# A change to a kernel

A Trainium2 kernel in raw Bass. Each change is traced through the code before it is run; then its result is given, and at the end why.

## The inputs

From the reference program:

~~~python
D_MODEL = 2048
BATCH = 1
SEQ = 256
DEPTH = 1
DEC_BATCH = 8
DEC_SEQ = 4
PAST_LEN = 256
PAGE_SIZE = 128
GDN_HEADS = 8
GDN_DK = 128
GDN_DV = 128
GDN_CONV = 4
GDN_CHUNK = 64
GDN_QK_W = GDN_HEADS * GDN_DK
GDN_V_W = GDN_HEADS * GDN_DV
DSA_HEADS = 8
DSA_KV_HEADS = 2
DSA_HEAD_DIM = 128
IDX_HEADS = 8
IDX_DIM = 64
IDX_SCALE = IDX_HEADS ** -0.5 * IDX_DIM ** -0.5
DSA_TOPK = 256
Q_BLOCK = 128
ROPE_THETA = 500000.0
ROPE_FRACTION = 4
D_FF = 5632
FFN_CONV = 3
NORM_EPS = 1e-6
kernel_name = "hybrid_gdn_dsa_convffn_decode_step"
~~~

The reference program's inputs, by name, type and shape:

~~~text
x_prompt: float32 [1, 256, 2048]
x_sample: float32 [8, 4, 2048]
c_prompt: float32 [1, 2048]
c_sample: float32 [8, 2048]
cache_k: float32 [1, 20, 128, 2, 128]
cache_v: float32 [1, 20, 128, 2, 128]
cache_idx_k: float32 [1, 20, 128, 64]
page_table: int32 [8, 2]
state_gdn: float32 [1, 8, 8, 128, 128]
state_gdn_conv: float32 [1, 8, 3, 3072]
state_ffn_conv: float32 [1, 8, 2, 11264]
w_ada: float32 [1, 2048, 12288]
b_ada: float32 [1, 12288]
g_norm1: float32 [1, 2048]
w_in: float32 [1, 2048, 10328]
w_gdn_conv: float32 [1, 4, 3072]
a_log: float32 [1, 8]
dt_bias: float32 [1, 8]
g_gdn_norm: float32 [1, 128]
w_gdn_out: float32 [1, 1024, 2048]
w_dsa_out: float32 [1, 1024, 2048]
w_o: float32 [1, 2048, 2048]
g_norm2: float32 [1, 2048]
w_up: float32 [1, 2048, 11264]
w_ffn_conv: float32 [1, 3, 11264]
b_ffn_conv: float32 [1, 11264]
w_down: float32 [1, 5632, 2048]
g_final: float32 [2048]
~~~

## The kernel

This version passes the check below. Parts that the changes do not touch are left out, as marked.

~~~python
from contextlib import ExitStack
import numpy as np
import concourse.bass as bass
from concourse import mybir
P = 128
D_MODEL, SEQ, DB, TS = 2048, 256, 8, 4
PAGE, PAST, NPOOL = 128, 256, 20
H, DK, CONV = 8, 128, 4
QH, KV, HD = 8, 2, 128
IH, ID = 8, 64
D_FF, FCONV = 5632, 3
ROPE_THETA, EPS = 500000.0, 1e-6
NS = DB * TS
N = SEQ + NS
NC = 1 + DB
NCP = NC + NC % 2
KT = D_MODEL // P
KS, CT = 4, 2
SLOT = KS * CT * P
RAW, RAW_A = 8, 4
RING, RING_A = 4, 2
QKV_T, Z_T, DSA_T = 3 * H, H, 16
FT = D_FF // P
FC = 4
NCH = FT // FC
HB = 4
LV = 7
L_S = PAST + TS
TOPK_P, TOPK_S = min(256, SEQ // 4), min(256, L_S // 4)
IDX_SCALE = IH ** -0.5 * ID ** -0.5
NEG_MASK, NEG_TAKEN, BIG = -2.0e38, -3.0e38, 1.0e30
HI_S = (CONV - 1) * DB
HI_F = (FCONV - 1) * DB
V_BADA = 0
V_G1 = V_BADA + 6 * KT
V_G2 = V_G1 + KT
V_GF = V_G2 + KT
V_WC = V_GF + KT
V_WF = V_WC + CONV * QKV_T
V_BF = V_WF + FCONV * 2 * FT
V_GN = V_BF + 2 * FT
V_ALL = V_GN + 1
PHASES = [("ada1", 2 * KT // CT * (KT // KS)), ("small", KT // KS), ("qkv", QKV_T // CT * (KT // KS)), ("z", Z_T // CT * (KT // KS)),
# ... lines 44 to 46 left out
BASE = {}
_b = 0
for _n, _c in PHASES:
    BASE[_n] = _b
    _b += _c
NSLOTS = _b
SUPERS = ((0, 4), (4, 4), (8, 3))
# ... lines 54 to 60 left out
def ffn_slots():
    per, up_of = 4 * (KT // KS) + KT // CT, (0, KT // KS, 2 * (KT // KS) + KT // CT, 3 * (KT // KS) + KT // CT)
    out = []
    for first, count in SUPERS:
        for c in range(first, first + count):
            for q in range(4):
                at = BASE["ffn"] + (q * (KT // KS) if c == 0 else per * c - KT // CT + up_of[q])
                out += [at + k for k in range(KT // KS)]
        for m in range(KT // CT):
            for c in range(first, first + count):
                out.append(BASE["last"] + m if c == NCH - 1 else BASE["ffn"] + per * c + 3 * KT // CT + m)
    return out
# ... lines 73 to 125 left out
CONST_SIZE = {"ident": P, "ones": P, "incl": P, "lev": LV * P, "smask": 4 * NS, "maskb": DB * NS,
              "bcol": DB, "rope": 4 * N, "rotm": 2 * P, "causal": 2 * SEQ, "causal_s": L_S,
              "sel": H, "fold": NCP, "eps": 1, "one": 1}
def decoder_step(nc, A, O):
    f32, f32r, i32 = mybir.dt.float32, mybir.dt.float32r, mybir.dt.int32
    ALU, ACT, AX = mybir.AluOpType, mybir.ActivationFunctionType, mybir.AxisListType
    ds = bass.ds
    ctx = ExitStack()
    with ctx:
        base0 = ((nc.sbuf_base + 31) // 32) * 32
        class Place:
            def __init__(self, at):
                self.at = at
            def take(self, name, shape, dt=f32):
                size = 4 * int(np.prod(shape[1:]))
                t = nc.alloc_sbuf_tensor_at(name, shape, dt, offset=self.at)
                self.at += (size + 31) // 32 * 32
                return t
# ... lines 144 to 158 left out
        ada = fixed.take("ada", [P, 6 * KT, NC])
        cact = fixed.take("cact", [P, KT, 2, NCP], f32r)
        ptab = fixed.take("ptab", [1, DB * (PAST // PAGE)], i32)
        heads_v = fixed.take("heads_v", [H, 2])
        cond_t = Place(fixed.at).take("cond_t", [2 * NCP, CT * P])
        rsb = fixed.take("rsb", [P, N])
        h_hi = fixed.take("h_hi", [P, KT, N], f32r)
        h_lo = fixed.take("h_lo", [P, KT, N], f32r)
        rest_a = Place(fixed.at).take("rest_a", [P, RAW_A, KS, CT * P], f32r)
        raw_a = fixed.take("raw_a", [P, RAW_A, KS, CT * P])
        hi_a = fixed.take("hi_a", [P, RING_A, KS, CT * P], f32r)
        ring_at = fixed.at
        hi_b = fixed.take("hi_b", [P, RING - RING_A, KS, CT * P], f32r)
        rest_b = Place(fixed.at).take("rest_b", [P, RAW - RAW_A, KS, CT * P], f32r)
        raw_b = fixed.take("raw_b", [P, RAW - RAW_A, KS, CT * P])
        raw = [raw_a[:, r, :, :] for r in range(RAW_A)] + [raw_b[:, r, :, :] for r in range(RAW - RAW_A)]
        rest = [rest_a[:, r, :, :] for r in range(RAW_A)] + [rest_b[:, r, :, :] for r in range(RAW - RAW_A)]
        w_hi = [hi_a[:, q, :, :] for q in range(RING_A)] + [hi_b[:, q, :, :] for q in range(RING - RING_A)]
        rest_at = fixed.at
        pl = Place(rest_at)
# ... lines 179 to 199 left out
        sm_t = ip.take("sm_t", [H, 2, N])
        assert ip.at <= qkv_at
        np_ = Place(qkv_at)
        sq = np_.take("sq", [P, 2, N])
        ht = np_.take("ht", [P, HB, N])
        hf = np_.take("hf", [P, HB, N])
        amul = np_.take("amul", [P, KT, NC])
        c_f = np_.take("c_f", [P, KT, NCP])
        gp = Place(ring_at)
        gc_t = gp.take("gc_t", [P, 3, H])
# ... lines 210 to 242 left out
        o_b = gq.take("o_b", [P, N])
        assert gp.at <= rest_at
        dp = Place(ring_at)
        v_c = dp.take("v_c", [P, DB, PAST // PAGE, KV * HD])
# ... lines 247 to 249 left out
        kt_c = dq_.take("kt_c", [P, DB, KV, L_S])
        assert dq_.at <= dsa_at
        dr = Place(dp.at)
        sc_p = dr.take("sc_p", [P, 2, SEQ])
# ... lines 254 to 259 left out
        vtok_s = dr.take("vtok_s", [P, KV * HD])
        assert dr.at <= rest_at, (dr.at, rest_at)
        dt_ = Place(tail_at)
        iqm = dt_.take("iqm", [P, IH, DB // 2, NS])
# ... lines 264 to 269 left out
        bias_p = dw.take("bias_p", [P, P + SEQ])
        assert dw.at <= tail_at
        du = Place(dsa_at + 12 * N * 4)
        dt2 = Place(tail_at)
        rtmp = dt2.take("rtmp", [P, N])
        q_m = dt2.take("q_m", [P, DB, NS])
        p_tm = dt2.take("p_tm", [P, 2, DB, NS])
        assert dt2.at <= tail_at + 4 * 4 * DB * NS + 4 * 2 * L_S
        q_r = du.take("q_r", [P, N])
        s_p = du.take("s_p", [P, P + SEQ])
        s_s = du.take("s_s", [NS, L_S])
        stat = du.take("stat", [P, 4, 3])
        assert du.at <= dsa_at + DSA_T * N * 4
        p_t = dt_.take("p_t", [P, 3, P])
        pn = dt_.take("pn", [NS, NS])
# ... lines 285 to 303 left out
        for q_ in (pl, gq, dt_, mp, fp, fh):
            assert q_.at <= nc.sbuf_usable_end, (q_.at, nc.sbuf_usable_end)
        bank = [ctx.enter_context(nc.psum_tensor(f"bank{i}", [P, 512], f32)) for i in range(8)]
        def sem(name):
            return ctx.enter_context(nc.semaphore(name))
        raw_in = [sem(f"raw_in{i}") for i in range(RAW)]
        raw_free = [sem(f"raw_free{i}") for i in range(RAW)]
        hi_ready = sem("hi_ready")
        lo_ready, lo_dve = sem("lo_ready"), sem("lo_dve")
        ring_free = sem("ring_free")
        cond_cp = sem("cond_cp")
        cond_done = sem("cond_done")
# ... lines 316 to 324 left out
        G = {n: sem("gdn_" + n) for n in (
            "sq ssq rowm bc nrm br qk gram kt e d t1 t1t x xs dt t kss ra rt rs u us kend qkd sa S1 ks ssm rb sb o "
            "sin spout ssout dve").split()}
        X = {n: sem("dsa_" + n) for n in (
# ... lines 329 to 336 left out
        gbase = {}
        for name, groups, sets in (("ada1", 2 * KT // CT, 2), ("small", 1, 1), ("qkv", QKV_T // CT, 2), ("z", Z_T // CT, 2),
                                   ("dsa", DSA_T // CT, 2), ("ada2", 4 * KT // CT, 1),
                                   ("out", 4 * (KT // CT), 4), ("wo", KT // CT, 3),
                                   ("up0", 16, 2), ("dn0", 8, 2), ("up1", 16, 2), ("dn1", 8, 2), ("up2", 12, 2), ("dn2", 8, 2)):
            gbase[name] = list(used)
            for s_ in range(sets):
                used[s_] += (groups - s_ + sets - 1) // sets
        def grp(name, sets, g, i=0, per=0):
            return g % sets, gbase[name][g % sets] + g // sets + i * (per // sets)
        stretches, uses = [], [0] * RAW
        for first, end, size in ((0, BASE["ada2"], RAW), (BASE["ada2"], BASE["out"], RAW_A), (BASE["out"], NSLOTS, RAW)):
            stretches.append((first, end, size, list(uses)))
            for s_ in range(end - first):
                uses[s_ % size] += 1
        def raw_at(name, j, i=0, per=0):
            s_ = BASE[name] + j
            first, _, size, before = next(t for t in stretches if t[0] <= s_ < t[1])
            return (s_ - first) % size, before[(s_ - first) % size] + (s_ - first) // size + i * (per // size)
        def wait_group(eng, name, g, i=0, per=0):
            if name == "out":
                j, per_j = 12 * (g // 4) + (3, 7, 9, 11)[g % 4], 3 * per
            elif name[:2] == "dn":
                k = SUPERS[int(name[2])][1]
                j, per_j = k * g + k - 1, k * per
            else:
                j, per_j = 4 * g + 3, 4 * per
            r, use = raw_at(name, j, i, per_j)
            eng.wait_ge(raw_free[r], use + 2)
        GA, XA = 3, 1
        assert (GA * H + XA * QH) * CT == 4 * KT
        def split_at(name, j, i=0, per=0):
            s_ = BASE[name] + j
            return s_ % (RING_A if BASE["ada2"] <= s_ < BASE["out"] else RING), s_ + i * per
        LO_DVE = BASE["small"] // 2
        block = ctx.enter_context(nc.Block())
        @block.sync
        def _(sp):
            def load(r, use, slot):
                sp.wait_ge(raw_free[r], use + 1)
                sp.dma_start(raw[r].rearrange("p k c -> p (k c)"),
                             A["stream"][ds(slot, 1), :, :].rearrange("s p n -> (s p) n")).then_inc(raw_in[r], 16)
            def load_one(r, use, at):
                sp.wait_ge(raw_free[r], use + 1)
                sp.dma_start(raw[r].rearrange("p k c -> p (k c)"), A["stream"][at, :, :]).then_inc(raw_in[r], 16)
            for n, (first, end, size, before) in enumerate(stretches):
                peel = 0
                if n == 2:
                    for r in range(size):
                        if r == RAW_A:
                            sp.wait_ge(X["end"], QH)
                        load(r, before[r], first + r)
                    peel = 1
                    end = BASE["ffn"]
                loops = (end - first) // size
                with sp.Fori(peel, loops) as i:
                    for r in range(size):
                        load(r, i + before[r], i * size + (first + r))
                for r in range(end - first - loops * size):
                    load(r, before[r] + loops, first + loops * size + r)
            for j, at in enumerate(ffn_slots()):
                r, use = raw_at("ffn", j)
                load_one(r, use, at)
            for part in range(4):
                k0, k1 = part * KT // 4, (part + 1) * KT // 4
                sp.wait_ge(y_ready, k1 // 2)
                sp.dma_start(O["y"][:, k0 * N:k1 * N], x[:, k0:k1, :].rearrange("p k n -> p (k n)")).then_inc(out_done, 16)
            sp.wait_ge(out_done, 16 * (7 + 4))
            sp.wait_ge(G["spout"], 16 * (H + 1))
            sp.wait_ge(G["ssout"], 16 * (H + 1))
        @block.gpsimd
        def _(pool):
            for r in range(RAW):
                pool.sem_inc(raw_free[r], 1)
            pool.sem_inc(ring_free, RING)
            pool.sem_inc(sq_used, 2)
            pool.sem_inc(h_lo_ready, HB)
            def lo(name, j, i=0, per=0):
                r, _ = raw_at(name, j, i, per)
                q, cnt = split_at(name, j, i, per)
                pool.wait_ge(hi_ready, cnt + 1)
                nc.gpsimd.tensor_tensor(rest[r], raw[r], w_hi[q].bitcast(f32), ALU.subtract).then_inc(lo_ready, 1)
            def h_rest(base):
                with pool.Fori(0, KT // HB) as i:
                    for s_ in range(HB):
                        pool.wait_ge(h_hi_ready, i * HB + base + s_ + 1)
                        k = i * HB + s_
                        nc.gpsimd.tensor_tensor(h_lo[:, ds(k, 1), :].rearrange("p k n -> p (k n)"), hf[:, s_, :],
                                                h_hi[:, ds(k, 1), :].rearrange("p k n -> p (k n)").bitcast(f32),
                                                ALU.subtract).then_inc(h_lo_ready, 1)
            def run(name, first, count, per):
                with pool.Fori(0, count // per) as i:
                    for j in range(per):
                        lo(name, first + j, i, per)
            pool.wait_ge(c_ready, 1)
            nc.gpsimd.tensor_tensor(cact[:, :, 1, :], c_f[:, :, :], cact[:, :, 0, :].bitcast(f32), ALU.subtract).then_inc(c_ready, 1)
            with pool.Fori(0, LO_DVE // 4) as i:
                for j in range(0, 8, 2):
                    lo("ada1", j, i, 8)
            for j in range(RING):
                lo("small", j)
            h_rest(0)
            run("qkv", 0, BASE["ada2"] - BASE["qkv"], 8)
            run("ada2", 0, BASE["out"] - BASE["ada2"], 8)
            run("out", 0, BASE["ffn"] - BASE["out"], 8)
            for j in range(RING):
                lo("ffn", j)
            h_rest(KT)
            for j in range(RING, 8):
                lo("ffn", j)
            run("ffn", 8, NSLOTS - BASE["ffn"] - 8, 8)
        @block.scalar
        def _(act):
            A_ = nc.scalar.activation
            act.sem_inc(conv_used, 2)
            for g_ in range(4):
                act.sem_inc(grp_free[g_], 1)
            act.dma_start(c_f[:, :, :].rearrange("p k n -> p (k n)"), A["c"]).then_inc(c_in, 16)
            act.dma_start(consts[:, :], A["consts"]).then_inc(const_in, 16)
            act.dma_start(vec[:, :], A["vec"]).then_inc(const_in, 16)
            act.dma_start(heads_v[:, :], A["heads_v"]).then_inc(const_in, 16)
            act.dma_start(x[:, :, :].rearrange("p k n -> p (k n)"), A["x"]).then_inc(x_in, 16)
            act.dma_start(ptab[:, :], A["ptab"]).then_inc(X["load"], 16)
            def hi(name, j, i=0, per=0):
                r, use = raw_at(name, j, i, per)
                q, cnt = split_at(name, j, i, per)
                act.wait_ge(raw_in[r], use * 16 + 16)
                act.wait_ge(ring_free, cnt + 1 + (RING - RING_A if name == "ada2" else 0))
                A_(w_hi[q], raw[r], ACT.Copy).then_inc(hi_ready, 1)
            act.wait_ge(c_in, 16)
            A_(c_f[:, :, :], c_f[:, :, :], ACT.Silu)
            act.drain()
            A_(cact[:, :, 0, :], c_f[:, :, :], ACT.Copy).then_inc(c_ready, 1)
            def squares_of(n, i, s_, tile_done=None, before=0):
                if tile_done is not None:
                    act.wait_ge(tile_done, i * 2 + (before + s_ + 1))
                act.wait_ge(sq_used, i * 2 + n * KT + s_ + 1)
                A_(sq[:, s_, :], x[:, ds(i * 2 + s_, 1), :].rearrange("p k n -> p (k n)"),
                   ACT.Square).then_inc(sq_ready, 1)
            def rms(n):
                act.wait_ge(ssq_ready, n + 1)
                if n == 0:
                    act.wait_ge(cond_done, KT)
                A_(rsb[:, :], bank[7][:, 0:N], ACT.Ln, bias=eps_c, scale=1.0 / D_MODEL)
                act.drain()
                A_(rsb[:, :], rsb[:, :], ACT.Exp, scale=-0.5).then_inc(rs_ready, 1)
            def h_round(base):
                with act.Fori(0, KT // HB) as i:
                    for s_ in range(HB):
                        act.wait_ge(h_t, i * HB + base + s_ + 1)
                        A_(h_hi[:, ds(i * HB + s_, 1), :].rearrange("p k n -> p (k n)"), hf[:, s_, :],
                           ACT.Copy).then_inc(h_hi_ready, 1)
            with act.Fori(0, KT // 2) as i:
                for s_ in range(2):
                    for j in range(4):
                        hi("ada1", 4 * s_ + j, i, 8)
                    act.wait_ge(x_in, 16)
                    squares_of(0, i, s_)
            act.wait_ge(const_in, 48)
            rms(0)
            for j in range(KT // KS):
                hi("small", j)
            h_round(0)
            act.wait_ge(h_t, KT)
            act.dma_start(cst[:, :, 0:HI_S], A["gdn_hist"].rearrange("p (t n) -> p t n", t=QKV_T)).then_inc(const_in, 16)
            LA = 4
            def silu_tiles(g, i=0, per=0):
                for c in range(CT):
                    n = g * CT + c
                    t = i * (per * CT) + n
                    act.wait_ge(conv_y, t + 1)
                    A_(qkv[:, ds(t, 1), :].rearrange("p k n -> p (k n)"), cy[:, c, :],
                       ACT.Silu).then_inc(conv_used, 1)
            for j in range(LA):
                hi("qkv", j)
            with act.Fori(0, 5) as i:
                for j in range(4):
                    hi("qkv", LA + j, i, 8)
                silu_tiles(0, i, 2)
                for j in range(4):
                    hi("qkv", LA + 4 + j, i, 8)
                silu_tiles(1, i, 2)
            for j in range(4):
                hi("qkv", 40 + LA + j)
            silu_tiles(10)
# ... lines 522 to 534 left out
            def z_tiles(g, i=0, per=0):
                bs, _ = grp("z", 2, g)
                wait_group(act, "z", g, i, per)
                for c in range(CT):
                    t = i * (per * CT) + g * CT + c
                    A_(z[:, ds(t, 1), :].rearrange("p k n -> p (k n)"), bank[2 * bs + c][:, 0:N], ACT.Silu)
                act.drain()
                act.sem_inc(grp_free[bs], 1)
# ... lines 543 to 557 left out
            def g_load(h):
                act.dma_start(st_in[:, :, :].rearrange("p b n -> p (b n)"),
                              A["state"][ds(h, 1), :, :].rearrange("h p n -> (h p) n")).then_inc(G["sin"], 16)
# ... lines 561 to 563 left out
            def squares(hr):
                A_(sqb[:, 0, :], qkv[:, ds(hr, 1), :].rearrange("p k n -> p (k n)"), ACT.Square)
                A_(sqb[:, 1, :], qkv[:, ds(hr + H, 1), :].rearrange("p k n -> p (k n)"), ACT.Square).then_inc(G["sq"], 1)
            def norms(n, m):
                act.wait_ge(G["ssq"], n)
                A_(nrm[:, 0, :], bank[2][:, 0:N], ACT.Ln, bias=eps_c)
                A_(nrm[:, 1, :], bank[3][:, 0:N], ACT.Ln, bias=eps_c)
                if m == 3:
                    A_(nrm[:, 2, :], bank[7][:, 0:N], ACT.Ln, bias=eps_c, scale=1.0 / DK)
                act.drain()
                A_(nrm[:, 0:m, :], nrm[:, 0:m, :], ACT.Exp, scale=-0.5).then_inc(G["nrm"], 1)
                act.wait_ge(G["bc"], n)
                for c in range(3):
                    last = A_(br[:, c, :], bank[4 + c][:, 0:N], ACT.Copy)
                last.then_inc(G["br"], 1)
            squares(0)
            norms(1, 2)
# ... lines 581 to 618 left out
            def gather(b, g):
                pid = act.value_load(ptab[0:1, 2 * b + g:2 * b + g + 1], min_val=0, max_val=NPOOL - 1)
                u = ID * (b % 2)
                act.dma_start(ik_c[u:u + ID, b // 2, PAGE * g:PAGE * (g + 1)],
                              A["cik"][ds(pid, 1), :, :].rearrange("s p n -> (s p) n")).then_inc(X["load"], 16)
                act.dma_start(kt_c[:, b, :, PAGE * g:PAGE * (g + 1)],
                              A["ck"][ds(pid, 1), :, :].rearrange("s p (k n) -> (s p) k n", k=KV)).then_inc(X["load"], 16)
                act.dma_start(v_c[:, b, g, :],
                              A["cv"][ds(pid, 1), :, :].rearrange("s p n -> (s p) n")).then_inc(X["load"], 16)
# ... lines 628 to 639 left out
            for n in range(3 * IH):
# ... lines 641 to 643 left out
                if n < 2 * IH:
                    A_(rel[:, n % 2, 0:SEQ], bank[2 + n % 2][:, 0:SEQ], ACT.Relu).then_inc(X["rel"], 1)
                    gather(n // 2, n % 2)
                else:
                    A_(rel[0:NS, n % 2, :], bank[2 + n % 2][0:NS, 0:L_S], ACT.Relu).then_inc(X["rel"], 1)
            act.wait_ge(X["load"], 16 * (1 + 3 * DB * (PAST // PAGE)))
            sc_ = HD ** -0.5
            def sparse_head(h, last):
                j0 = 4 * GA * H
                hi("ada2", j0 + 1, h, 4 * XA)
# ... lines 654 to 661 left out
                hi("ada2", j0 + 3, h, 4 * XA)
                if not last:
                    hi("ada2", j0 + 4, h, 4 * XA)
            with act.Fori(0, QH - 1) as h:
                sparse_head(h, False)
            sparse_head(QH - 1, True)
            def gate_tiles(which, i, g0):
                bs, _ = grp("out", 4, 4 * g0 + which)
                wait_group(act, "out", 4 * g0 + which, i, 8)
                act.wait_ge(mix_done, i * 2 + g0 + 1)
                for c in range(CT):
                    last = A_(sg[:, which, c, :], bank[2 * bs + c][:, 0:N], ACT.Sigmoid)
                last.then_inc(g_sig, 1)
                act.wait_ge(g_sig, (i * 2 + g0) * 2 + which + 1)
                act.sem_inc(grp_free[bs], 1)
# ... lines 677 to 680 left out
            def out_body(i, hold=0):
                for g0 in range(2):
                    for j in range(4):
                        hi("out", LA + 12 * g0 + j, i, 24)
                    gate_tiles(0, i, g0)
                    for j in range(4, 8):
                        hi("out", LA + 12 * g0 + j, i, 24)
                    gate_tiles(1, i, g0)
                    for j in range(8, 12):
                        hi("out", LA + 12 * g0 + j, i, 24)
# ... lines 691 to 697 left out
            for j in range(LA, 32):
                hi("wo", j)
                if j >= 11 and j % 4 == 3:
                    for s_ in range(2):
                        squares_of(1, (j - 11) // 4, s_, x_done)
# ... lines 703 to 709 left out
            AC = ACT.Copy
            def taps(name, g, y, t, i=0, per=0):
                bs, _ = grp(name, 2, g)
                wait_group(act, name, g, i, per)
                for c in range(CT):
                    A_(y[:, c, 0:SEQ], bank[2 * bs + c][:, 0:SEQ], AC, scale=vec[:, ds(t + (c + V_WF + (FCONV - 1) * 2 * FT), 1)])
                for c in range(CT):
                    A_(fpt[:, ds(t + c, 1), :].rearrange("p k n -> p (k n)"), bank[2 * bs + c][:, SEQ - FCONV + 1:SEQ], AC)
                    last = A_(ftl[:, ds(t + c, 1), :].rearrange("p k n -> p (k n)"), bank[2 * bs + c][:, N - HI_F:N], AC)
                last.then_inc(tap_done, 1)
            def silu_pair(p, t):
                act.wait_ge(y_done, p + 1)
                act.wait_ge(act_done, p + 1)
                for c in range(CT):
                    last = A_(bank[4 + c][:, 0:N], y_g[:, c, :], ACT.Silu, bias=vec[:, ds(t + (c + V_BF), 1)])
                last.then_inc(sil_done, 1)
            def act_round(p, at):
                act.wait_ge(act_done, p + 2)
                for c in range(CT):
                    last = A_(act_hi[:, ds(at + c, 1), :].rearrange("p k n -> p (k n)"), bank[6 + c][:, 0:N], AC)
                last.then_inc(act_hi_done, 1)
            for j in range(LA, 8):
                hi("ffn", j)
# ... lines 733 to 752 left out
                        for j in range(8, 16):
                            hi(f"dn{n}", j, i, 8)
            act.wait_ge(tap_done, 4 * NCH)
            act.dma_start(O["ffn_tail_s"], ftl[:, :, :].rearrange("p t n -> p (t n)")).then_inc(out_done, 16)
            act.dma_start(O["ffn_tail_p"], fpt[:, :, :].rearrange("p t n -> p (t n)")).then_inc(out_done, 16)
            k = SUPERS[-1][1]
            for m in range(KT // CT):
                for j in range(8 if m == 0 else 7 + k * m, min(7 + k * m + k, k * KT // CT)):
                    hi("dn2", j)
                act.wait_ge(down_done, (len(SUPERS) - 1) * (KT // CT) + m + 1)
                for s_ in range(CT):
                    squares_of(2, m, s_)
            rms(2)
        @block.vector
        def _(dve):
            V = nc.vector
            T_, S_, STT, CP = V.tensor_tensor, V.tensor_scalar, V.scalar_tensor_tensor, V.tensor_copy
            row = lambda a: a.rearrange("p k n -> p (k n)")
            def cond_copy(name, g, sets, i=0, per=0):
                wait_group(dve, name, g, i, per)
                CP(cond_t[:, :], bank[2 * (g % sets)][0:2 * NCP, 0:CT * P]).then_inc(cond_cp, 1)
            def cond_bias(name, g, sets, i=0, per=0):
                n0 = g + (2 * KT // CT if name == "ada2" else 0)
                dve.wait_ge(cond_done, i * per + (n0 + 1))
                t = i * (per * CT) + n0 * CT
                T_(ada[:, ds(t, CT), :], bank[2 * (g % sets) + 1][:, 0:CT * NCP].rearrange("p (c n) -> p c n", c=CT)[:, :, 0:NC],
                   vec[:, ds(t + V_BADA, CT)].unsqueeze(2).to_broadcast([P, CT, NC]), ALU.add).then_inc(grp_free[g % sets], 1)
            dve.sem_inc(mix_done, 1)
            def ada1_pair(first, i=0):
                for g in (first, first + 1):
                    for j in (4 * g + 1, 4 * g + 3):
                        r, _ = raw_at("ada1", j, i, 8)
                        q, n = split_at("ada1", j, i, 8)
                        dve.wait_ge(hi_ready, n + 1)
                        T_(rest[r], raw[r], w_hi[q].bitcast(f32), ALU.subtract).then_inc(lo_dve, 1)
                        if j % 4 == 1 and g > 0:
                            cond_bias("ada1", g - 1, 2, i, 2)
                    cond_copy("ada1", g, 2, i, 2)
                    if g == 0:
                        dve.wait_ge(const_in, 48)
            dve.sem_inc(cond_cp, 2)
            ada1_pair(0)
            with dve.Fori(0, KT // CT - 2) as i:
                ada1_pair(2, i)
            ada1_pair(KT - 2)
            cond_bias("ada1", KT - 1, 2)
            dve.wait_ge(x_in, 16)
            dve.drain()
            def scale_shift(n, sub):
                gcol = V_G1 if n == 0 else V_G2
                g_b = vec[:, gcol:gcol + KT].unsqueeze(2).to_broadcast([P, KT, NC])
                STT(amul[:, :, :], ada[:, (3 * sub + 1) * KT:(3 * sub + 2) * KT, :], 1.0, g_b, ALU.add, ALU.mult)
                dve.drain()
                dve.wait_ge(rs_ready, n + 1)
                with dve.Fori(0, KT // HB) as i:
                    for s_ in range(HB):
                        k = i * HB + s_
                        T_(ht[:, s_, :], row(x[:, ds(k, 1), :]), rsb[:, :], ALU.mult)
                    dve.drain()
                    for s_ in range(HB):
                        k = i * HB + s_
                        dve.wait_ge(h_lo_ready, i * HB + n * KT + s_ + 1)
                        am, sh = row(amul[:, ds(k, 1), :]), row(ada[:, ds(k + 3 * sub * KT, 1), :])
                        S_(hf[:, s_, 0:SEQ], ht[:, s_, 0:SEQ], am[:, 0:1], sh[:, 0:1], ALU.mult, ALU.add)
                        T_(ht[:, s_, SEQ:].rearrange("p (t b) -> p t b", b=DB), ht[:, s_, SEQ:].rearrange("p (t b) -> p t b", b=DB),
                           am[:, 1:NC].unsqueeze(1).to_broadcast([P, TS, DB]), ALU.mult)
                    dve.drain()
# ... lines 820 to 829 left out
            def conv(psum, c, src, y, st, tile, tap0, taps, hist, ntile, keep):
# ... lines 831 to 833 left out
                for w_ in range(taps):
# ... lines 835 to 837 left out
                    if w_ == 0:
                        S_(y[:, c, 0:SEQ], sp_, wc, None, ALU.mult)
                        S_(y[:, c, SEQ:], ss_, wc, None, ALU.mult)
                        CP(row(keep[:, ds(tile, 1), :]), src[:, c, SEQ:SEQ + taps - 1])
                    else:
                        STT(y[:, c, 0:SEQ], sp_, wc, y[:, c, 0:SEQ], ALU.mult, ALU.add)
                        last = STT(y[:, c, SEQ:], ss_, wc, y[:, c, SEQ:], ALU.mult, ALU.add)
                    if w_ < taps - 1:
                        dve.drain()
                return last
            bs, _ = grp("small", 1, 0)
            wait_group(dve, "small", 0)
            CP(ikk[:, :], bank[0][:, 0:N])
            CP(sm_a[:, :], bank[1][0:H, 0:N])
# ... lines 852 to 883 left out
            for c in range(2):
                S_(rows[:, 3, c * P:(c + 1) * P], rows[:, 0, c * P:(c + 1) * P], rows[:, 0, (c + 1) * P - 1:(c + 1) * P], None, ALU.subtract)
            T_(rows[:, 3, SEQ:].rearrange("p (t b) -> p t b", b=DB), rows[:, 0, SEQ:].rearrange("p (t b) -> p t b", b=DB),
               rows[:, 0, N - DB:N].unsqueeze(1).to_broadcast([H, TS, DB]), ALU.subtract).then_inc(row_dve, 1)
            with dve.Fori(0, 4) as i:
                for g in range(2):
                    bs, _ = grp("dsa", 2, g)
                    wait_group(dve, "dsa", g, i, 2)
                    for c in range(CT):
                        last = CP(row(dsa[:, ds(i * 4 + 2 * g + c, 1), :]), bank[2 * bs + c][:, 0:N])
                    dve.drain()
                    dve.sem_inc(grp_free[bs], 1)
# ... lines 896 to 900 left out
            def head_rows(hr):
                S_(rows_m[:, :, :], rows[:, 0:3, :], sel[0:H, ds(hr, 1)], None, ALU.mult).then_inc(G["rowm"], 1)
            def head_qk(hr, n):
                dve.wait_ge(G["nrm"], n)
                STT(qk[:, 0, :], row(qkv[:, ds(hr, 1), :]), DK ** -0.5, nrm[:, 0, :], ALU.mult, ALU.mult)
                T_(qk[:, 1, :], row(qkv[:, ds(hr + H, 1), :]), nrm[:, 1, :], ALU.mult).then_inc(G["qk"], 1)
# ... lines 907 to 910 left out
            with dve.Fori(0, H) as h:
                v_h = row(qkv[:, ds(h + 2 * H, 1), :])
                def level_mask(l):
                    T_(bt_p[:, l % 2, :, :], at_p[:, :, :], lev[:, l, :].unsqueeze(1).to_broadcast([P, 2, P]), ALU.mult)
                dve.wait_ge(G["br"], h + 1)
                for c in range(2):
                    S_(e_p[:, c, :], br[:, 0, c * P:(c + 1) * P], gc_t[:, c, ds(h, 1)], 0.0, ALU.subtract, ALU.min)
                S_(e_s[:, :], br[0:NS, 0, SEQ:], gc_t[0:NS, 2, ds(h, 1)], 0.0, ALU.subtract, ALU.min)
                dve.drain()
                dve.sem_inc(G["e"], 1)
# ... lines 921 to 936 left out
                dve.drain()
                T_(tt[:, 0:2, :], ident.unsqueeze(1).to_broadcast([P, 2, P]), tt[:, 0:2, :], ALU.subtract)
                T_(tt_s[:, 0, :], ident[0:NS, 0:NS], tt_s[:, 0, :], ALU.subtract)
                dve.drain()
                dve.sem_inc(G["t1"], 1)
# ... lines 942 to 948 left out
                for l in range(1, LV):
                    if l < LV - 1:
                        level_mask(l + 1)
                    if l == 1:
# ... lines 953 to 956 left out
                        dve.drain()
                        T_(r_ts[:, :], v_h[:, SEQ:], r_ts[:, :], ALU.subtract)
                    if l == 2:
                        T_(r_ts[:, :], r_ts[:, :], br[:, 1, SEQ:], ALU.mult)
# ... lines 961 to 974 left out
                    if l == 5:
                        cond_bias("ada2", 0, 1, h, GA)
                    dve.wait_ge(G["dt"], h * (LV - 1) + l)
                    w_ = 4 if l < LV - 1 else 2
                    tv = tt[:, 0:w_, :].rearrange("p c n -> p (c n)")
                    T_(tv, tv, bank[5][:, 0:w_ * P], ALU.subtract)
                    if l == 1:
                        T_(tt_s[:, 0, :], tt_s[:, 0, :], bank[3][0:NS, 0:NS], ALU.subtract)
                    dve.drain()
                    dve.sem_inc(G["t"], 1)
# ... lines 985 to 992 left out
                dve.drain()
                T_(r_t[:, :], v_h[:, P:2 * P], r_t[:, :], ALU.subtract)
                dve.drain()
                T_(r_t[:, :], r_t[:, :], br[:, 1, P:2 * P], ALU.mult)
                dve.drain()
                dve.sem_inc(G["rb"], 1)
                for m, bk in enumerate((5, 7)):
                    dve.wait_ge(G["ssm"], h * 2 + m + 1)
                    so = st_out[:, 4 * m:4 * m + 4, :].rearrange("p b n -> p (b n)")
                    T_(so, so, bank[bk][:, :], ALU.add)
                cond_bias("ada2", 1, 1, h, GA)
                dve.wait_ge(G["sb"], h + 1)
                CP(o_b[:, 0:SEQ], bank[2][:, 0:SEQ])
# ... lines 1006 to 1062 left out
            def take_eight(r, which):
                for s_, w_, t8 in which:
                    V.max(out=t8, in_=w_ if r else s_)
                dve.drain()
                for s_, w_, t8 in which:
                    V.match_replace(out=w_, in_to_replace=t8, in_values=w_ if r else s_, imm_value=NEG_TAKEN)
                dve.drain()
# ... lines 1070 to 1081 left out
            for r in range(max(IH, TOPK_P // 8)):
                if r < TOPK_P // 8:
                    take_eight(r, sets[0:2])
                if r < IH:
                    accumulate(2 * IH + r)
            T_(sc_s[:, :], sc_s[:, :], causal_s[0:NS, :], ALU.min)
            dve.drain()
            for r in range(TOPK_P // 8):
                take_eight(r, sets[2:3])
            s_, w_, t8 = sets[2]
            V.max(out=t8, in_=w_)
            dve.drain()
# ... lines 1094 to 1110 left out
            def turn_q(hr, n):
                dve.wait_ge(X["rotq"], n)
                T_(rtmp[:, :], bank[2][:, 0:N], rope[:, 1, :], ALU.mult)
                T_(q_r[:, :], row(dsa[:, ds(hr, 1), :]), rope[:, 0, :], ALU.mult)
                dve.drain()
                T_(q_r[:, :], q_r[:, :], rtmp[:, :], ALU.add)
                dve.drain()
                T_(q_m[:, :, :], q_r[:, SEQ:].unsqueeze(1).to_broadcast([P, DB, NS]), maskb, ALU.mult)
                dve.drain()
                dve.sem_inc(X["q"], 1)
            turn_q(0, 1)
            with dve.Fori(0, QH) as h:
# ... lines 1123 to 1157 left out
                dve.drain()
                T_(row(do_lo[:, ds(h, 1), :]), bank[5][:, 0:N], row(do_hi[:, ds(h, 1), :]).bitcast(f32), ALU.subtract)
                dve.drain()
                cond_bias("ada2", GA * H, 1, h, XA)
                dve.sem_inc(X["end"], 1)
            dve.wait_ge(out_done, 16 * 5)
            with dve.Fori(0, 4) as i:
                for g0 in range(2):
                    for which in range(2):
# ... lines 1167 to 1169 left out
                        for c in range(CT):
                            T_(mt[:, c, :] if which == 0 else sg[:, 1, c, :], bank[2 * bs + c][:, 0:N], sg[:, which, c, :], ALU.mult)
                        dve.drain()
                        dve.sem_inc(grp_free[bs], 1)
# ... lines 1174 to 1179 left out
                    for c in range(CT):
                        k = i * 4 + 2 * g0 + c
                        T_(row(mix_lo[:, ds(k, 1), :]), mt[:, c, :], row(mix[:, ds(k, 1), :]).bitcast(f32), ALU.subtract)
                    dve.drain()
                    dve.sem_inc(mix_done, 1)
# ... lines 1185 to 1240 left out
            def up_pair(name, half, first, i):
# ... lines 1242 to 1249 left out
                for c in range(CT):
                    last = STT(bank[6 + c][:, 0:N], y_v[:, c, :], vec[:, ds(t + (c + FT + V_BF), 1)], bank[4 + c][:, 0:N], ALU.add, ALU.mult)
                dve.drain()
                dve.sem_inc(act_done, 1)
                dve.wait_ge(act_hi_done, p + 2)
                for c in range(CT):
                    T_(row(act_lo[:, ds(at + c, 1), :]), bank[6 + c][:, 0:N], row(act_hi[:, ds(at + c, 1), :]).bitcast(f32), ALU.subtract)
                dve.drain()
                dve.sem_inc(act_ready, 1)
            for n, (first, count) in enumerate(SUPERS):
                with dve.Fori(0, count) as i:
                    for half in range(2):
                        up_pair(f"up{n}", half, first, i)
                for m in range(KT // CT):
                    bs, _ = grp(f"dn{n}", 2, m)
                    wait_group(dve, f"dn{n}", m)
                    residual(bs, 2 * m, 5 * KT)
                    dve.sem_inc(grp_free[bs], 1)
                    dve.sem_inc(down_done, 1)
            dve.wait_ge(rs_ready, 3)
            with dve.Fori(0, KT // 2) as i:
                for s_ in range(2):
                    k = i * 2 + s_
                    xt = row(x[:, ds(k, 1), :])
                    last = STT(xt, xt, vec[:, ds(k + V_GF, 1)], rsb[:, :], ALU.mult, ALU.mult)
                dve.drain()
                dve.sem_inc(y_ready, 1)
        @block.tensor
        def _(pe):
            MM = nc.tensor.matmul
            row = lambda a: a.rearrange("p k n -> p (k n)")
            def tr(out, in_, n):
                return nc.tensor.transpose(out, in_, ident[0:n, 0:n])
            def wait_rest(name, j, i, per):
                _, cnt = split_at(name, j, i, per)
                if name != "ada1":
                    pe.wait_ge(lo_ready, cnt + (1 - LO_DVE))
                elif j % 2 == 0:
                    pe.wait_ge(lo_ready, i * (per // 2) + (j // 2 + 1))
                else:
                    pe.wait_ge(lo_dve, i * (per // 2) + (j // 2 + 1))
            def cond(name, g, sets, s_, i=0, per=0):
                j = 4 * g + s_
                if s_ == 0:
                    n0 = g + (2 * KT // CT if name == "ada2" else 0)
                    pe.wait_ge(cond_cp, i * per + (n0 + 3 - sets))
                r, _ = raw_at(name, j, i, 4 * per)
                q, n = split_at(name, j, i, 4 * per)
                out = bank[2 * (g % sets)]
                pe.wait_ge(hi_ready, n + 1)
                for k in range(KS):
                    MM(out[0:2 * NCP, 0:CT * P], cact[:, s_ * KS + k, :, :].rearrange("p m n -> p (m n)"), w_hi[q][:, k, :],
                       start=(s_ == 0 and k == 0), stop=False)
                wait_rest(name, j, i, 4 * per)
                for k in range(KS):
                    last = MM(out[0:NCP, 0:CT * P], cact[:, s_ * KS + k, 0, :], rest[r][:, k, :],
                              start=False, stop=(s_ * KS + k == KT - 1))
                    if k == 0:
                        last.then_inc(ring_free, 1)
                last.then_inc(raw_free[r], 1)
            def turn(name, g, sets, i=0, per=0):
                n0 = g + (2 * KT // CT if name == "ada2" else 0)
                bs, cnt = grp(name, sets, g, i, per)
                pe.wait_ge(cond_cp, i * per + (n0 + 3))
                pe.wait_ge(grp_free[bs], cnt + 1)
                for c in range(CT):
                    last = MM(bank[2 * bs + 1][:, c * NCP:(c + 1) * NCP], cond_t[:, c * P:(c + 1) * P],
                              cv["fold"][0:2 * NCP, :], start=True, stop=True)
                last.then_inc(cond_done, 1)
            def slot(name, j, hi_of, lo_of, banks, first, last_, i=0, per=0):
                r, _ = raw_at(name, j, i, per)
                q, cnt = split_at(name, j, i, per)
                pe.wait_ge(hi_ready, cnt + 1)
                for k in range(KS):
                    for c in range(CT):
                        w_ = w_hi[q][:, k, c * P:(c + 1) * P]
                        MM(banks[c][:, 0:N], w_, hi_of(k), start=(first and k == 0), stop=False)
                        ins = MM(banks[c][:, 0:N], w_, lo_of(k), start=False, stop=False)
                wait_rest(name, j, i, per)
                for k in range(KS):
                    for c in range(CT):
                        ins = MM(banks[c][:, 0:N], rest[r][:, k, c * P:(c + 1) * P], hi_of(k),
                                 start=False, stop=(last_ and k == KS - 1))
                        if k == 0 and c == 0:
                            ins.then_inc(ring_free, 1)
                ins.then_inc(raw_free[r], 1)
            def group(name, sets, g, j0, nslots, hi_t, lo_t, i=0, per_g=0, per_j=0, norm=None, chunk=None):
                bs, cnt = grp(name, sets, g, i, per_g)
                banks = (bank[2 * bs], bank[2 * bs + 1])
                pe.wait_ge(grp_free[bs], cnt + 1)
                for s_ in range(nslots):
                    if norm is not None:
                        pe.wait_ge(h_lo_ready, norm * KT + HB + (s_ + 1) * KS)
                        pe.wait_ge(h_hi_ready, norm * KT + (s_ + 1) * KS)
                    if chunk is not None:
                        pe.wait_ge(act_ready, 2 * (chunk + s_) + 2)
                    slot(name, j0 + s_, lambda k: hi_t(s_ * KS + k), lambda k: lo_t(s_ * KS + k), banks,
                         s_ == 0, s_ == nslots - 1, i, per_j)
            hh, hl = (lambda k: h_hi[:, k, :]), (lambda k: h_lo[:, k, :])
            def norm_part(n, s_, i=0):
                pe.wait_ge(sq_ready, 2 * i + (n * KT + s_ + 1))
                MM(bank[7][:, 0:N], ones, sq[:, s_ % 2, :], start=(s_ == 0), stop=(s_ == KT - 1)).then_inc(sq_used, 1)
            def norm_end(n):
                pe.wait_ge(sq_used, (n + 1) * KT + 2)
                pe.sem_inc(ssq_ready, 1)
            pe.wait_ge(c_ready, 2)
            def ada1_pair(first, i=0):
                for g in (first, first + 1):
                    for s_ in range(KT // KS):
                        cond("ada1", g, 2, s_, i, 2)
                        if s_ == 1 and g > 0:
                            turn("ada1", g - 1, 2, i, 2)
                    if g == 0:
                        pe.wait_ge(const_in, 48)
                    norm_part(0, g, i)
# ... lines 1365 to 1367 left out
            ada1_pair(KT - 2)
            turn("ada1", KT - 1, 2)
            norm_end(0)
            group("small", 1, 0, 0, 4, hh, hl, norm=0)
            with pe.Fori(0, 6) as i:
                for g in range(2):
# ... lines 1374 to 1381 left out
            for g in (DSA_T // CT - 2, DSA_T // CT - 1):
                bs, cnt = grp("dsa", 2, g)
                pe.wait_ge(grp_free[bs], cnt + 2)
            for m, bk in ((0, 2), (3, 3)):
                for c in range(3):
                    w_ = P if c < 2 else NS
                    ins = tr(bank[bk][0:w_, c * H:(c + 1) * H], rows[:, m, c * P:c * P + w_], H)
            ins.then_inc(row_tr, 1)
            def head_sums(n, last_o):
                pe.wait_ge(G["rowm"], n)
                pe.wait_ge(G["sq"], n)
                if last_o:
                    MM(bank[7][:, 0:N], ones, sqb[:, 2, :], start=True, stop=True)
                MM(bank[2][:, 0:N], ones, sqb[:, 0, :], start=True, stop=True)
                MM(bank[3][:, 0:N], ones, sqb[:, 1, :], start=True, stop=True).then_inc(G["ssq"], 1)
                for m in range(3):
                    ins = MM(bank[4 + m][:, 0:N], ones[0:H, :], rows_m[:, m, :], start=True, stop=True)
                ins.then_inc(G["bc"], 1)
            head_sums(1, False)
            with pe.Fori(0, H) as h:
                def fill(n):
                    cond("ada2", n // 4, 1, n % 4, h, GA)
# ... lines 1404 to 1425 left out
                for l in range(1, LV):
                    pe.wait_ge(G["t"], h * LV + l)
                    for c in range(2):
                        if l == 1 and c == 1:
                            MM(bank[4][0:NS, 2 * P:2 * P + NS], bt_s[:, :], tt_s[:, 1, :], start=True, stop=True)
                        ins = MM(bank[4][:, c * P:(c + 1) * P], bt_p[:, l % 2, c, :], tt[:, 2 + c, :], start=True, stop=True)
# ... lines 1432 to 1436 left out
                    for c in range(2):
                        if l == 1 and c == 1:
                            MM(bank[3][0:NS, 0:NS], x_s[:, :], tt_s[:, 0, :], start=True, stop=True)
                        ins = MM(bank[5][:, c * P:(c + 1) * P], x_p[:, c, :], tt[:, c, :], start=True, stop=True)
# ... lines 1441 to 1458 left out
                def sample_states(m):
                    for b in range(4):
                        ins = MM(bank[(5, 7)[m]][:, b * P:(b + 1) * P], kmask[:, 4 * m + b, :], u_s[:, :], start=True, stop=True)
                    ins.then_inc(G["ssm"], 1)
# ... lines 1463 to 1469 left out
                MM(bank[6][:, 0:P], tt[:, 1, :], r_p[:, :], start=True, stop=True).then_inc(G["u"], 1)
                MM(bank[2][:, P:2 * P], st_p[:, :], qdec[:, :], start=True, stop=False)
                pe.wait_ge(G["us"], h * 2 + 2)
                MM(bank[3][:, 0:P], kend[:, 1, :], u_p[:, :], start=True, stop=True)
                MM(bank[2][:, P:2 * P], u_p[:, :], qkd_p[:, 1, :], start=False, stop=True).then_inc(G["sb"], 1)
                head_sums(h + 2, True)
                fill(10)
# ... lines 1477 to 1490 left out
            for c in range(3):
                w_ = P if c < 2 else NS
                ins = tr(bank[6][0:w_, c * IH:(c + 1) * IH], sm_iw[:, c * P:c * P + w_], IH)
            ins.then_inc(X["vt"], 1)
            pe.wait_ge(X["rotd"], len(turned))
            for n in range(3 * IH):
# ... lines 1497 to 1500 left out
                if n < 2 * IH:
                    c = n // IH
                    ins = MM(bank[2 + n % 2][:, 0:SEQ], dsa[pr, 12 + h_ // 2, c * P:(c + 1) * P], ikk[pr, 0:SEQ], start=True, stop=True)
                else:
                    if n == 2 * IH:
                        pe.wait_ge(X["newk"], 1)
# ... lines 1507 to 1511 left out
            with pe.Fori(0, QH) as h:
                def fill(n):
                    cond("ada2", GA * H, 1, n, h, XA)
# ... lines 1515 to 1540 left out
                for g in range(2):
                    for b in range(DB):
                        MM(bank[2][0:NS, 0:P], p_tm[:, g, b, :], v_c[:, b, g, ds(kv * HD, HD)], start=(g == 0 and b == 0), stop=False)
                MM(bank[2][0:NS, 0:P], pn_t[:, :], vtok_s[:, ds(kv * HD, HD)], start=False, stop=True).then_inc(X["o"], 1)
                fill(2)
                fill(3)
# ... lines 1547 to 1594 left out
def slots_of(w, tiles):
    k, c = w.shape
    a = w.reshape(k // (KS * P), KS, P, c // (CT * P), CT * P)
    return a.transpose(3, 0, 2, 1, 4).reshape(c // (CT * P), k // (KS * P), P, SLOT)
def feature_major(a):
    t, f = a.shape
    return np.ascontiguousarray(a.reshape(t, f // P, P).transpose(2, 1, 0))
def columns(v):
    return v.reshape(-1, P).T
def kernel(**inputs):
    import concourse.bacc as bacc
    from concourse.bass_utils import run_bass_kernel_spmd
    I = {k: np.asarray(v) for k, v in inputs.items()}
# ... lines 1608 to 1611 left out
    small = np.concatenate([ik_w, ik_w, pad(a_w, 32), pad(b_w, 32), pad(iw_w, 64)], 1)
# ... lines 1613 to 1634 left out
    A = {
# ... lines 1636 to 1656 left out
    for name, a in A.items():
        a = np.ascontiguousarray(a)
        arrays[f"in_{name}"] = a
        aps[name] = nc.dram_tensor(f"in_{name}", a.shape, mybir.dt.from_np(a.dtype), kind="ExternalInput").ap()
    for name, shape in outs.items():
        oaps[name] = nc.dram_tensor(f"out_{name}", shape, mybir.dt.float32, kind="ExternalOutput").ap()
# ... lines 1663 to 1665 left out
    def tokens(a, tiles):
        return a.reshape(-1, tiles, N).transpose(2, 1, 0).reshape(N, -1)
    def split(a):
        return a[:SEQ], a[SEQ:].reshape(TS, DB, -1).transpose(1, 0, 2)
    def tails(a, n_cols):
        t = a.reshape(P, -1, n_cols)
        return t.transpose(2, 1, 0).reshape(n_cols, -1)
# ... lines 1673 to 1687 left out
~~~

## The check

Each version is built for the chip and then run in the instruction-level simulator with its race detector on. The run must end, and the outputs must be finite and agree with the reference within bounds. A version can fail by a data race, a semaphore race, a deadlock, NaN or inf, wrong values, a read of memory that it has not written, or a refusal by the build. The simulator fills memory that was never written with NaN and refuses most reads of bytes that still belong to an earlier tile.

## Change 1, to the kernel above

~~~diff
--- before.py
+++ after.py
@@ -366,9 +366,15 @@
         GA, XA = 3, 1
         assert (GA * H + XA * QH) * CT == 4 * KT
         def split_at(name, j, i=0, per=0):
+            if name == "ada1":
+                assert j % 4 < 3 and per % 4 == 0
+                k = j // 4 * 3 + j % 4
+                return k % (RING - 1), k + i * (per // 4 * 3)
             s_ = BASE[name] + j
-            return s_ % (RING_A if BASE["ada2"] <= s_ < BASE["out"] else RING), s_ + i * per
-        LO_DVE = BASE["small"] // 2
+            return s_ % (RING_A if BASE["ada2"] <= s_ < BASE["out"] else RING), s_ - WHOLE + i * per
+        WHOLE = BASE["small"] // 4
+        LO_DVE = BASE["small"] // 4
+        assert (BASE["small"] - WHOLE) % RING == 0
         block = ctx.enter_context(nc.Block())
         @block.sync
         def _(sp):
@@ -430,7 +436,7 @@
                         lo(name, first + j, i, per)
             pool.wait_ge(c_ready, 1)
             nc.gpsimd.tensor_tensor(cact[:, :, 1, :], c_f[:, :, :], cact[:, :, 0, :].bitcast(f32), ALU.subtract).then_inc(c_ready, 1)
-            with pool.Fori(0, LO_DVE // 4) as i:
+            with pool.Fori(0, BASE["small"] // 8) as i:
                 for j in range(0, 8, 2):
                     lo("ada1", j, i, 8)
             for j in range(RING):
@@ -461,7 +467,7 @@
                 r, use = raw_at(name, j, i, per)
                 q, cnt = split_at(name, j, i, per)
                 act.wait_ge(raw_in[r], use * 16 + 16)
-                act.wait_ge(ring_free, cnt + 1 + (RING - RING_A if name == "ada2" else 0))
+                act.wait_ge(ring_free, cnt + 1 + {"ada2": RING - RING_A, "ada1": 1}.get(name, 0))
                 A_(w_hi[q], raw[r], ACT.Copy).then_inc(hi_ready, 1)
             act.wait_ge(c_in, 16)
             A_(c_f[:, :, :], c_f[:, :, :], ACT.Silu)
@@ -488,7 +494,7 @@
                            ACT.Copy).then_inc(h_hi_ready, 1)
             with act.Fori(0, KT // 2) as i:
                 for s_ in range(2):
-                    for j in range(4):
+                    for j in range(3):
                         hi("ada1", 4 * s_ + j, i, 8)
                     act.wait_ge(x_in, 16)
                     squares_of(0, i, s_)
@@ -780,13 +786,12 @@
             dve.sem_inc(mix_done, 1)
             def ada1_pair(first, i=0):
                 for g in (first, first + 1):
-                    for j in (4 * g + 1, 4 * g + 3):
-                        r, _ = raw_at("ada1", j, i, 8)
-                        q, n = split_at("ada1", j, i, 8)
-                        dve.wait_ge(hi_ready, n + 1)
-                        T_(rest[r], raw[r], w_hi[q].bitcast(f32), ALU.subtract).then_inc(lo_dve, 1)
-                        if j % 4 == 1 and g > 0:
-                            cond_bias("ada1", g - 1, 2, i, 2)
+                    r, _ = raw_at("ada1", 4 * g + 1, i, 8)
+                    q, n = split_at("ada1", 4 * g + 1, i, 8)
+                    dve.wait_ge(hi_ready, n + 1)
+                    T_(rest[r], raw[r], w_hi[q].bitcast(f32), ALU.subtract).then_inc(lo_dve, 1)
+                    if g > 0:
+                        cond_bias("ada1", g - 1, 2, i, 2)
                     cond_copy("ada1", g, 2, i, 2)
                     if g == 0:
                         dve.wait_ge(const_in, 48)
@@ -1287,15 +1292,22 @@
                 elif j % 2 == 0:
                     pe.wait_ge(lo_ready, i * (per // 2) + (j // 2 + 1))
                 else:
-                    pe.wait_ge(lo_dve, i * (per // 2) + (j // 2 + 1))
+                    pe.wait_ge(lo_dve, i * (per // 4) + (j // 4 + 1))
             def cond(name, g, sets, s_, i=0, per=0):
                 j = 4 * g + s_
                 if s_ == 0:
                     n0 = g + (2 * KT // CT if name == "ada2" else 0)
                     pe.wait_ge(cond_cp, i * per + (n0 + 3 - sets))
-                r, _ = raw_at(name, j, i, 4 * per)
+                r, use = raw_at(name, j, i, 4 * per)
+                out = bank[2 * (g % sets)]
+                if name == "ada1" and s_ == 3:
+                    pe.wait_ge(raw_in[r], use * 16 + 16)
+                    for k in range(KS):
+                        last = MM(out[0:NCP, 0:CT * P], c_f[:, s_ * KS + k, :], raw[r][:, k, :],
+                                  start=False, stop=(s_ * KS + k == KT - 1))
+                    last.then_inc(raw_free[r], 1)
+                    return
                 q, n = split_at(name, j, i, 4 * per)
-                out = bank[2 * (g % sets)]
                 pe.wait_ge(hi_ready, n + 1)
                 for k in range(KS):
                     MM(out[0:2 * NCP, 0:CT * P], cact[:, s_ * KS + k, :, :].rearrange("p m n -> p (m n)"), w_hi[q][:, k, :],
~~~

### Trace

1. Hunks in order.
 - `split_at`: "ada1" gets its own count, three ring places; other names subtract `WHOLE` = 16. `LO_DVE` goes from 32 to 16.
 - Pool loop bound is rewritten as `BASE["small"] // 8`.
 - `hi`: ada1 waits for `ring_free` with an extra 1.
 - Scalar loop: three rounds per group instead of four.
 - DVE `ada1_pair`: only slot `4g+1` is subtracted.
 - PE: `lo_dve` count changes; `cond` with ada1 and `s_ == 3` multiplies `c_f` by `raw[r]` directly, waiting on `raw_in[r]`.

2. Constants. KT = 16, KS = 4, CT = 2, so ada1 has 16 groups and `BASE["small"]` = 64 slots. `WHOLE` = 16, so 48 slots are split. (64-16) % 4 = 0, and the assert holds. `WHOLE` is assigned after `split_at` is defined but before any block calls it. The new assert inside sees j%4 in 0..2 from `hi`, `lo`, DVE and PE (the `s_ == 3` path returns before `split_at` and `wait_rest`), with per 8.

3. Numbering. j = 0,1,2,4,5,6 give k = 0,1,2,3,4,5, and per = 8 gives +6 a trip. 6 % 3 = 0, so the static place q stays right in loops. Scalar issues k in that order. j = 9 at i = 0 gives k = 7, the same as j = 1 at i = 1 (1+6). Last: j = 62 gives k = 47. `hi_ready` at k+1 names the right round for DVE, Pool and PE.

4. Ring waits in ada1. Place k%3 was last held by k-3. Its release makes `ring_free` = 4 + (k-2) = k+2, and `hi` waits for cnt+1+1 = k+2. k = 0 waits 2, below the initial 4; k = 3 waits 5, which is the release of k = 0; k = 47 waits 49, the release of k = 44. The release sits on the first MM of the rest pass, after the hi MMs and after `wait_rest`, so the Pool or DVE read of `w_hi[q]` has ended too. Exact.

5. Does the change from three places to four leave a hole? small j = 0 has q = 64%4 = 0, cnt 48, and waits `ring_free` >= 49, i.e. 45 releases, k = 0..44. Place 0 was last held by k = 45, whose release gives 50. By this semaphore alone the write could land on a live buffer. Between them on the scalar queue is `rms(0)`, with `act.wait_ge(cond_done, KT)`. `cond_done` reaches 16 only with `turn("ada1", KT - 1, 2)`, issued on PE after all of group 15. The Trainium skill's TensorE page says matmuls start and complete in program order, so k = 45, 46, 47 are read out. That wait closes the hole. Place 3 has no ada1 user.

6. Later counts. Before slot s >= 64 there are s-16 releases and s-16 rounds, matching `s_ - WHOLE`. qkv j = 0: s = 68, cnt 52, waits 53 = 4 + 49 releases, the 49th being small 0 in place 0. ada2, with its extra 2, sees both sides shifted by 16 alike. The scalar lines 522 to 534 and others are not shown; the helpers used in them carry the shift if they call `hi`.

7. `lo_ready`. Pool does 64//8 = 8 trips of four, 32 increments, as before. small j on PE waits 48+j+1-16 = 33+j, the 33rd for j = 0. Correct. Even ada1 slots: j = 0,2,4,6 wait 1,2,3,4, plus 4 a trip. Correct.

8. `lo_dve`. DVE increments once a group. PE waits i*2 + j//4 + 1: j = 1 gives 1, j = 5 gives 2, j = 9 gives 3, j = 61 gives 16. Correct.

9. The direct product. Who writes `raw[r]`? The SP load, `then_inc(raw_in[r], 16)`. For group g, r = 3 or 7; use = j//8 + i. PE waits use*16+16: 16 for j = 3, 128 for j = 63. Could a later DMA meet this wait with another's partial increments? The next load of r waits `raw_free[r]` >= use+2, which comes only from this slot's last MM, so one load per place is in flight and the full 16 is needed. No DVE or Pool instruction writes `rest[r]` over these bytes now, as the `4g+3` subtraction is gone and Pool takes only even j. Thus PE sees whole fp32 weights.

10. `raw_free`: one increment per slot remains, so `wait_group` with j = 4g+3 and `use + 2` still means group g is finished, covering the earlier slots by PE order. The first small slot in place 3 (s = 67) has use 8 and waits for 144 on `raw_in[3]`; nine loads give it.

11. Who writes `c_f` before PE reads it, and who afterwards? DMA, then Silu in place, `act.drain()`, then the Copy increments `c_ready`; Pool adds the second and PE starts with `pe.wait_ge(c_ready, 2)`. Its place is from `qkv_at`, after `sq`, `ht`, `hf` and `amul`, all disjoint. Over those bytes come later the qkv tiles, written only after the qkv groups on PE. `amul`, `ht` and `hf` are written after DVE's last `cond_bias`, itself behind `cond_done` 16. No printed writer touches `c_f` during ada1.

12. Operand rules. Stationary `c_f[:, 12+k, :]` is [128,10] fp32, moving `raw[r][:, k, :]` is [128,256] fp32, output is [10,256] in one bank. Both operands are fp32, like `cond_t` with `fold` in `turn`, so no f32r operand needs a rounded producer. PE reads SBUF and writes PSUM.

13. Values. Rows 0..9 gather c_hi*w_hi + c_hi*w_rest for slots 0..2 and all of c*w for slot 3; rows 10..19 hold c_lo*w_hi for slots 0..2. `fold` adds the halves, so none of these terms is missing or doubled. `start` only occurs at slot 0, k 0, over 20 rows; the later MMs accumulate on set bits in the same quadrant. `stop` is at 12+3 = 15 = KT-1. Precision is no worse.

14. Deadlock check, group g. Scalar rounds 3g..3g+2, then squares g (needs g-1 norm parts). Round 3g+3 needs PE's slot 0 of g, which needs `cond_cp` g+1, i.e. copy g-2. DVE does its subtraction before `cond_bias(g-1)`, whose `turn` follows slot 1. The turn needs `cond_cp` g+2, which copies 0..g-1 give. The copy of g then needs slot 3, which needs SP alone. `norm_part(g)` needs squares g, queued before the rounds of g+1. No cycle, at g = 0, 7 or 15.

15. Weighing. Every count agrees in first, middle and last trips. The riskiest new access is the small round into place 0, whose ring wait is one release short; `act.wait_ge(cond_done, KT)` in `rms(0)` covers it. The second is PE's read of `raw[r]`, closed by `raw_in` and `raw_free`. The forecast is a pass, with residual doubt in unprinted lines only.

Verdict before the run: it passes the check (chance of passing: 90 in 100).

### Result

The version passed the check. It also gave the right result on a Trainium2 chip.

## Why change 1 passed

A near version failed with a data race:

~~~text
RaceCondition: Single-core race (core 0)
WRITE(hi_a_61) without proper synchronization with prior op READ(hi_a_61) which is DVE instruction #3, but this WRITE is only synchronized with DVE instructions through #1.
Prior Instruction I-4209 : DVE TensorTensor wait:S[hi_ready]>=5 out=[dt.float32r@rest_b_63_set+1024:[[4096, 128], [1, 1024]]] in=[dt.float32@raw_b_64_set+1024:[[4096, 128], [1, 1024]], dt.float32@hi_a_61_set:[[2048, 128], [1, 1024]]] op=AluOpType.subtract  update:S[lo_dve]++1
[cut]
~~~

From that version to this one:

~~~diff
--- before.py
+++ after.py
@@ -370,5 +370,5 @@
                 assert j % 4 < 3 and per % 4 == 0
                 k = j // 4 * 3 + j % 4
-                return k % RING, k + i * (per // 4 * 3)
+                return k % (RING - 1), k + i * (per // 4 * 3)
             s_ = BASE[name] + j
             return s_ % (RING_A if BASE["ada2"] <= s_ < BASE["out"] else RING), s_ - WHOLE + i * per
@@ -468,5 +468,5 @@
                 q, cnt = split_at(name, j, i, per)
                 act.wait_ge(raw_in[r], use * 16 + 16)
-                act.wait_ge(ring_free, cnt + 1 + (RING - RING_A if name == "ada2" else 0))
+                act.wait_ge(ring_free, cnt + 1 + {"ada2": RING - RING_A, "ada1": 1}.get(name, 0))
                 A_(w_hi[q], raw[r], ACT.Copy).then_inc(hi_ready, 1)
             act.wait_ge(c_in, 16)
~~~

The easiest break is the reuse of a `w_hi` place across a loop trip. `q` is fixed when the loop body is built, while the count advances by 6 a trip. `k % (RING - 1)` survives this because 6 % 3 = 0. The extra 1 in `hi` makes round k wait for `ring_free` >= k+2, which is the release of round k-3, the last holder of that place.

The near version used `k % RING`. Its body rounds took places 0,1,2,3,0,1 and the next trip started at 0 again. Round 6 (i = 1, j = 0) therefore wrote the place of round 4, but waited only for `ring_free` >= 7, which is three releases, rounds 0 to 2.

The message's DVE read of `hi_a_61` waits `hi_ready` >= 5 and writes `rest_b` at +1024, so it is round 4, slot j = 5, place 0. The write is not named; it is likely round 6. "Only synchronized with DVE instructions through #1" fits a wait that stops short of round 4. The deciding rule comes from the code: this wait, or an earlier one on the writing engine's queue, must cover the last holder's reads of the place.

Going from three places to four, small slot 0 waits for 49, while round 45 in place 0 releases at 50. `act.wait_ge(cond_done, KT)` in `rms(0)` comes first on the scalar queue and covers it.

The trace in hindsight. The forecast was right. Steps 3 and 4 decided it: a trip of 6 keeps the place at modulus 3, and the wait k+2 names the release of k-3 (k = 3 waits 5, k = 47 waits 49). Step 5 found the real soft spot, 49 against 50, and closed it with the `cond_done` wait. Step 6 left the scalar lines 522 to 534 open, and step 8's middle trips on PE rest on the left-out lines 1365 to 1367; the pass settles both for the simulator. The fp32 product of `c_f` and `raw[r]` in steps 12 and 13 is borne out by the right result on the chip.

To carry over. When a ring's place index is fixed at build time inside a loop, check that the rounds per trip are a multiple of the number of places, that the free wait names the release of that place's last holder, and what covers the first rounds after the ring size changes.
